# A change to a kernel

A Trainium2 kernel in Tile. Each change is traced through the code before it is run; then its result is given, and at the end why.

## The inputs

From the reference program:

~~~python
D_MODEL = 1024
BATCH = 1
SEQ = 2048
DEPTH = 1
HEAD_DIM = 64
SSM_WIDTH = 3 * D_MODEL // 8
FFT_WIDTH = D_MODEL // 4
ATT_WIDTH = D_MODEL - SSM_WIDTH - FFT_WIDTH
SSM_GROUP = 16
SSM_GROUPS = SSM_WIDTH // SSM_GROUP
SSM_STATE = 64
FFT_HEADS = FFT_WIDTH // HEAD_DIM
N_Q_HEADS = ATT_WIDTH // HEAD_DIM
N_KV_HEADS = 2
GQA_GROUP = N_Q_HEADS // N_KV_HEADS
KV_WIDTH = N_KV_HEADS * HEAD_DIM
IN_WIDTH = SSM_WIDTH + FFT_WIDTH + ATT_WIDTH + 2 * KV_WIDTH
WINDOW = 128
BLOCK = 128
KV_SPAN = 3 * BLOCK
D_FF = ((8 * D_MODEL // 3 + 255) // 256) * 256
DT_MIN = 1e-3
DT_MAX = 1e-1
RMS_EPS = 1e-6
NEG_INF = -1e30
kernel_name = 'hybrid_s5_fnet_swa_convffn_encoder'
_drawn_inputs = setup_inputs
def setup_inputs(seed: int = 0) -> dict:
    key = jax.random.key(seed)
    ks = iter(jax.random.split(key, 32))
    nrm = lambda shape, scale: scale * jax.random.normal(next(ks), shape, jnp.float32)
    L, D, G, P = DEPTH, D_MODEL, SSM_GROUPS, SSM_STATE
    lam_im_base = jnp.pi * jnp.arange(P, dtype=jnp.float32)
    return {
        'x': nrm((BATCH, SEQ, D), 1.0),
        'c': nrm((BATCH, D), 1.0),
        'w_ada': nrm((L, D, 6 * D), 0.5 * D ** -0.5),
        'b_ada': nrm((L, 6 * D), 0.01),
        'g_pre_mix': 1.0 + nrm((L, D), 0.05),
        'g_post_mix': 1.0 + nrm((L, D), 0.05),
        'g_pre_ffn': 1.0 + nrm((L, D), 0.05),
        'g_post_ffn': 1.0 + nrm((L, D), 0.05),
        'w_in': nrm((L, D, IN_WIDTH), D ** -0.5),
        'lam_re': -0.5 + nrm((L, 2, G, P), 0.01),
        'lam_im': lam_im_base + nrm((L, 2, G, P), 0.01),
        'log_dt': jax.random.uniform(next(ks), (L, 2, G), jnp.float32,
                                     minval=math.log(DT_MIN), maxval=math.log(DT_MAX)),
        'b_re': nrm((L, 2, G, P, SSM_GROUP), (2 * SSM_GROUP) ** -0.5),
        'b_im': nrm((L, 2, G, P, SSM_GROUP), (2 * SSM_GROUP) ** -0.5),
        'c_re': nrm((L, G, SSM_GROUP, P), (2 * P) ** -0.5),
        'c_im': nrm((L, G, SSM_GROUP, P), (2 * P) ** -0.5),
        'd_skip': nrm((L, SSM_WIDTH), 1.0),
        'w_glu': nrm((L, SSM_WIDTH, SSM_WIDTH), SSM_WIDTH ** -0.5),
        'w_fft': nrm((L, FFT_HEADS, HEAD_DIM, HEAD_DIM), HEAD_DIM ** -0.5),
        'sink': nrm((L, N_Q_HEADS), 1.0),
        'w_out': nrm((L, D, D), D ** -0.5),
        'w_up': nrm((L, D, 2 * D_FF), D ** -0.5),
        'conv_w': nrm((L, 3, 2 * D_FF), 3 ** -0.5),
        'conv_b': nrm((L, 2 * D_FF), 0.01),
        'w_down': nrm((L, D_FF, D), D_FF ** -0.5),
    }
def setup_inputs(seed=0):
    import zlib
    import numpy as np
    out = dict(_drawn_inputs(seed))
    spreads = {}
    factors = {'b_ada': 3.643,
     'g_post_ffn': 2.819,
     'lam_re': 64.0,
     'log_dt': 24.76,
     'b_re': 22.984,
     'b_im': 23.968,
     'conv_b': 8.0,
     'lam_im': 8.0,
     'c_re': 8.0,
     'c_im': 8.0}
    for name, (base, spread) in spreads.items():
        noise = np.random.default_rng([zlib.crc32(name.encode()), seed]).standard_normal(out[name].shape)
        drawn = base * np.exp(spread * noise) if base else spread * noise
        out[name] = __import__('jax').numpy.asarray(drawn.astype(out[name].dtype))
    for name, factor in factors.items():
        out[name] = (out[name] * factor).astype(out[name].dtype)
    return out
~~~

## The kernel

This version passes the check below. Parts that the changes do not touch are left out, as marked.

~~~python
import math
from contextlib import ExitStack
import numpy as np
import concourse.bass as bass
import concourse.tile as tile
from concourse import mybir
F32 = mybir.dt.float32
F16 = mybir.dt.float16
I32 = mybir.dt.int32
AF = mybir.ActivationFunctionType
ALU = mybir.AluOpType
X = mybir.AxisListType.X
P = 128
T = 2048
KD = 8
NFF = 22
UB = 1028
SW = 256.0
SA = 16.0
ISC = 1.0 / (SW * SA)
DELTA = 8e-6
LOG2E = 1.4426950408889634
MAGIC = 12582912.0
# ... lines 24 to 28 left out
PI_SAFE = 3.1415925
SIN_C = [(-1.0) ** k / math.factorial(2 * k + 1) for k in range(6, 0, -1)]
COS_C = [(-1.0) ** k / math.factorial(2 * k) for k in range(7, 0, -1)]
EXP_C = [1.0 / 5040, 1.0 / 720, 1.0 / 120, 1.0 / 24, 1.0 / 6, 0.5, 1.0]
HI, LO = 0, 1
class Fut:
    def __init__(self):
        self.t, self.val, self.done = 0.0, None, False
    def set(self, t, val=None):
        self.t, self.val, self.done = t, val, True
class Sem:
    def __init__(self, n):
        self.free = [0.0] * n
    def give(self, t, n=1):
        self.free += [t] * n
        self.free.sort()
class Sched:
    def __init__(self):
        self.clk = {}
        self.procs = []
        self.fresh = []
        self.seq = 0
    def spawn(self, gen, prio=0):
        self.seq += 1
        p = [prio, self.seq, gen, None, True]
        self.fresh.append(p)
# ... lines 55 to 72 left out
    def run(self):
        while True:
            moved = True
            while moved:
                moved = False
                while self.fresh:
                    p = self.fresh.pop(0)
                    if self._advance(p, None):
                        self.procs.append(p)
                        self.procs.sort(key=lambda q: (q[0], q[1]))
                    moved = True
                for p in list(self.procs):
                    r = p[3]
                    if r[0] == "w" and r[1].done:
                        val = r[1].t
                    elif r[0] == "acq" and len(r[1].free) >= r[2] + (r[3] if len(r) > 3 else 0):
                        n = r[2]
                        val = r[1].free[n - 1]
# ... lines 91 to 99 left out
            for p in self.procs:
# ... lines 101 to 103 left out
                st = max(self.clk.get(r[0], 0.0), r[2])
                if best is None or st < best[0] - 1e-9:
                    best = (st, p)
            assert best is not None, ("emission is stuck", [(p[1], p[2].__qualname__, p[3]) for p in self.procs])
            st, p = best
            r = p[3]
# ... lines 110 to 112 left out
def cols(ap):
    n = 1
    for d in ap.shape[1:]:
        n *= d
    return n
class Builder:
    UNITS = 48
    PTAGS = {"z": 3, "s": 4, "m": 1}
    LAT = 0.12
    ATT_SLACK = (0.0, 10.0)
    NORM_SLACK = 2.0
    def __init__(self, tc, ctx, A, O):
        self.tc, self.nc, self.A, self.O = tc, tc.nc, A, O
        nc = self.nc
        self.V, self.S, self.G, self.PE, self.SP = nc.vector, nc.scalar, nc.gpsimd, nc.tensor, nc.sync
        self.n = 0
        self.cpool = ctx.enter_context(tc.tile_pool(name="cst", bufs=1))
        self.pool = ctx.enter_context(tc.tile_pool(name="main", bufs=1))
        self.psum = ctx.enter_context(tc.tile_pool(name="ps", bufs=1, space=bass.MemoryType.PSUM))
        self.dram = ctx.enter_context(tc.tile_pool(name="dr", bufs=1, space=bass.MemoryType.DRAM))
        self.sc = Sched()
        self.bank = {k: Sem(n) for k, n in self.PTAGS.items()}
    def nm(self, s):
        self.n += 1
        return f"{s}_{self.n}"
    def u(self, shape, dt=F32):
        full = UB * 4 // (2 if dt == F16 else 4)
        cnt = int(np.prod(shape))
        assert cnt <= full, (shape, dt)
        t = self.pool.tile([P, full], dt, tag="u", name=self.nm("u"), bufs=self.UNITS)
        return self.shape(t[:, :cnt], shape)
    @staticmethod
    def shape(v, shape):
        names = "abcde"[:len(shape)]
        if len(shape) == 1:
            return v
        return v.rearrange(f"p ({' '.join(names)}) -> p {' '.join(names)}", **dict(zip(names, shape)))
    def ps(self, tag):
        return self.psum.tile([P, 512], F32, tag="p" + tag, name=self.nm("ps" + tag), bufs=self.PTAGS[tag])
    def const(self, shape, dt=F32, name="c"):
        return self.cpool.tile(list(shape), dt, name=self.nm(name))
    def dt(self, shape, dt):
        return self.dram.tile(list(shape), dt, name=self.nm("d"))
    def dma(self, t, out, in_, rows=None):
        nbytes = out.shape[0] * cols(out) * (2 if out.dtype == F16 else 4)
        t = yield ("Q", max(0.5, nbytes / 340e3), t)
        self.SP.dma_start(out, in_)
        return t + 2.0
    def act(self, t, out, in_, func, **kw):
        t = yield ("A", 0.2 + 0.00084 * cols(out), t)
        self.S.activation(out, in_, func, **kw)
        return t + self.LAT
    def tt(self, t, out, a, b, op, eng="V"):
        t = yield (eng, 0.07 + (0.00105 if eng == "V" else 0.0022) * cols(out), t)
        (self.V if eng == "V" else self.G).tensor_tensor(out, a, b, op)
        return t + self.LAT
    def ts(self, t, out, a, s1, s2, op0, op1=None, eng="V"):
        t = yield (eng, 0.12 + (0.0008 if eng == "V" else 0.001) * cols(out), t)
        e = self.V if eng == "V" else self.G
        if op1 is None:
            e.tensor_scalar(out, a, s1, s2, op0)
        else:
            e.tensor_scalar(out, a, s1, s2, op0, op1)
        return t + self.LAT
    def stt(self, t, out, a, s, b, op0, op1):
        t = yield ("V", 0.13 + 0.00105 * cols(out), t)
        self.V.scalar_tensor_tensor(out, a, s, b, op0, op1)
        return t + self.LAT
    def cast(self, t, out, a, eng="G"):
        if eng == "G":
            return self.ts(t, out, a, 1.0, 1.0, ALU.mult, ALU.mult, eng="G")
        return self.act(t, out, a, AF.Copy)
    def scan(self, t, out, d0, d1):
        t = yield ("V", 0.1 + 0.00105 * cols(out), t)
        self.V.tensor_tensor_scan(out, d0, d1, 0.0, ALU.mult, ALU.add)
        return t + self.LAT
    def mset(self, t, out, v, eng="V"):
        t = yield (eng, 0.06 + 0.0003 * cols(out), t)
        (self.V if eng == "V" else self.G).memset(out, v)
        return t + self.LAT
    def mm(self, t, ops):
        c = 0.0
        for o, a, b, _, _ in ops:
            n = cols(o)
            c += max(0.426, 0.001676 * n) if a.dtype == F32 else max(0.056, 0.000422 * n)
        t = yield ("PE", c, t)
        for o, a, b, st, sp in ops:
            self.PE.matmul(o, a, b, start=st, stop=sp)
        return t + self.LAT
    def mm3(self, t, out, w, rhs, first=True, last=True):
        (wh, wl), (rh, rl) = w, rhs
        return self.mm(t, [(out, wh, rh, first, False), (out, wl, rh, False, False), (out, wh, rl, False, last)])
    def wstream(self, items, q, lead, raw):
        for (src, n), f in zip(items, q):
            t = yield ("acq", lead, 1)
            tr = yield ("acq", raw, 1)
            wf = self.u([n, P])
            w = self.u([2, n, P], F16)
            t = yield from self.dma(max(t, tr), wf, src.rearrange("p (k m) -> p k m", k=n))
            t = yield from self.act(t, w[:, HI], wf, AF.Copy, scale=SW)
            t = yield from self.stt(t, w[:, LO], wf, SW, w[:, HI], ALU.mult, ALU.subtract)
            raw.give(t)
            f.set(t, w)
    def weights(self, items, lead, raw=2, prio=0):
        q = [Fut() for _ in items]
        ls = Sem(lead)
        self.sc.spawn(self.wstream(items, q, ls, Sem(raw)), prio)
        return q, ls
    def rnorm(self, t, ssq, cn, r, s, slack=0.0):
        tb = yield ("acq", self.bank["m"], 1)
        p = self.ps("m")[:, :cn]
        t = yield from self.mm(max(t + slack, tb), [(p, self.ones, ssq, True, True)])
        t = yield from self.act(t, r, p, AF.Abs_reciprocal_sqrt)
        t = yield from self.act(t, s, r, AF.Square)
        t = yield from self.stt(t, s, p, -0.5, s, ALU.mult, ALU.mult)
        self.bank["m"].give(t)
        t = yield from self.stt(t, r, s, 1.5, r, ALU.add, ALU.mult)
        return t
    def mod_scale(self, slots):
        A = self.A
        self.a1 = self.const([P, 8])
        g16, b1 = self.const([P, 8]), self.const([P, 8])
        one, row = self.const([1, 1]), self.const([1, 512])
        yield from self.mset(0, one, 1.0)
        t = yield ("w", self.f_cst)
        yield from self.ts(t, g16, self.gains[:, 0], SA, None, ALU.mult)
        t0 = yield from self.ts(t, b1, self.bada[:, 8:16], 1.0, None, ALU.add)
        for h in range(2):
            o = slice(4 * h, 4 * h + 4)
            ws = []
            for q in range(4):
                ta = yield ("acq", slots, 1)
                w = self.u([2, 512])
                ta = yield from self.dma(ta, w, A["w_ada0"][h, q].rearrange("p (a b) -> p a b", a=2))
                ws.append((w, ta))
            self.f_ml[h].set(ta)
            tb = yield ("acq", self.bank["s"], 2)
            ps, pc = self.ps("s"), self.ps("s")
            t = max(t0, tb)
            for q, (w, ta) in enumerate(ws):
                t = yield from self.mm(max(t, ta), [(ps[0:1], self.ccol[:, 2 * q + j:2 * q + j + 1], w[:, j],
                                                     q == 0 and j == 0, q == 3 and j == 1) for j in range(2)])
                slots.give(t)
            t = yield from self.act(t, row, ps[0:1], AF.Copy)
            t = yield from self.mm(t, [(pc[:, j:j + 1], row[:, j * P:(j + 1) * P], one, True, True)
                                       for j in range(4)])
            t = yield from self.tt(t, self.a1[:, o], pc[:, 0:4], b1[:, o], ALU.add)
            self.bank["s"].give(t, 2)
            t = yield from self.tt(t, self.a1[:, o], self.a1[:, o], g16[:, o], ALU.mult)
            self.f_a1[h].set(t)
    def mod_shift(self, slots):
        A = self.A
        self.s1, mod = self.const([P, 8]), self.const([P, 8])
        yield ("w", self.f_ml[0])
        self.crep = self.u([1024])
        tc_ = yield from self.dma(0, self.crep, A["c"].to_broadcast([P, 1024]))
        for k in range(8):
            if k == 4:
                yield ("w", self.f_ml[1])
            t = yield ("acq", slots, 1)
            w = self.u([1024])
            t = yield from self.dma(t, w, A["w_ada"][k])
            t = yield ("V", 1.2, max(t, tc_))
            self.V.tensor_tensor_reduce(out=w, in0=w, in1=self.crep, op0=ALU.mult, op1=ALU.add, scale=1.0, scalar=0.0,
                                        accum_out=mod[:, k:k + 1])
            slots.give(t)
            o = slice(k, k + 1)
            t = yield from self.ts(t, self.s1[:, o], mod[:, o], self.bada[:, o], SA, ALU.add, ALU.mult)
            ta = yield ("w", self.f_a1[k // 4])
            self.f_as[k].set(max(t, ta))
    def setup(self):
        A = self.A
# ... lines 285 to 295 left out
    def mod_rest(self):
        A, V = self.A, self.V
        mod = self.const([P, 32])
        yield ("w", self.f_as[7])
        for j in range(32):
            w = self.u([1024])
            t = yield from self.dma(0, w, A["w_ada"][8 + j])
            t = yield ("V", 1.2, t)
            V.tensor_tensor_reduce(out=w, in0=w, in1=self.crep, op0=ALU.mult, op1=ALU.add, scale=1.0, scalar=0.0,
                                   accum_out=mod[:, j:j + 1])
        self.gm, self.a2, self.s2, self.gf = (self.const([P, 8]) for _ in range(4))
        t = yield from self.tt(t, mod, mod, self.bada[:, 16:48], ALU.add)
        yield from self.tt(t, self.gm, mod[:, 0:8], self.gains[:, 1], ALU.mult)
        yield from self.tt(t, self.gf, mod[:, 24:32], self.gains[:, 3], ALU.mult)
        yield from self.ts(t, self.s2, mod[:, 8:16], SA, None, ALU.mult)
        t1 = yield from self.ts(t, self.a2, mod[:, 16:24], 1.0, SA, ALU.add, ALU.mult)
        t = yield from self.tt(t1, self.a2, self.a2, self.gains[:, 2], ALU.mult)
        self.f_modr.set(t)
    def affine_split(self, t, x, r, a, b, hi, lo):
        t = yield from self.stt(t, x, x, a, r, ALU.mult, ALU.mult)
        t = yield from self.act(t, hi, x, AF.Identity, bias=b)
        t = yield from self.stt(t, lo, x, b, hi, ALU.add, ALU.subtract)
        return t
    def affine_split2(self, t, x, r, a, b, hi, lo):
        t = yield from self.tt(t, x, x, r, ALU.mult, eng="G")
        t = yield from self.act(t, hi, x, AF.Identity, scale=a, bias=b)
        t = yield from self.act(t, x, x, AF.Identity, scale=a, bias=b)
        t = yield from self.tt(t, lo, x, hi, ALU.subtract)
        return t
    def norm_x(self, c, slots):
        t0 = yield ("acq", slots, 1)
        if c:
            yield ("w", self.f_as[7])
        xs, tx = [], []
        for q in range(4):
            x = self.u([2, 512])
            tx.append((yield from self.dma(t0, x, self.A["x"][:, 2 * q:2 * q + 2, c * 512:(c + 1) * 512])))
            xs.append(x)
        acc = None
        for q in range(4):
            sq = self.u([2, 512])
            t = yield from self.act(tx[q], sq, xs[q], AF.Square)
            if acc is None:
                acc = sq
            else:
                t = yield from self.tt(t, acc, acc, sq, ALU.add, eng="G" if c and q < 3 else "V")
        t = yield from self.stt(t, acc[:, 0], acc[:, 0], DELTA, acc[:, 1], ALU.add, ALU.add)
        rt = self.u([2, 512])
        tr = yield from self.rnorm(t, acc[:, 0], 512, rt[:, 0], rt[:, 1])
        h = self.h[c] = [[self.u([4, 512], F16) for _ in range(2)] for _ in range(2)]
        for q in range(4):
            for k in (2 * q, 2 * q + 1):
                ta = yield ("w", self.f_as[k])
                ta = yield from (self.affine_split2 if k % 2 else self.affine_split)(
                    max(tr, ta), xs[q][:, k % 2], rt[:, 0], self.a1[:, k:k + 1], self.s1[:, k:k + 1],
                    h[HI][k // 4][:, k % 4], h[LO][k // 4][:, k % 4])
                self.f_h[k][c].set(ta)
        slots.give(ta)
    def hk(self, k, c, sl=slice(None)):
        return tuple(self.h[c][x][k // 4][:, k % 4, sl] for x in range(2))
    def ztile(self, w, tw, c, spare=0):
        t = yield ("acq", self.bank["z"], 1, spare)
        ps = self.ps("z")
        t = max(t, tw)
        for k in range(8):
            th = yield ("w", self.f_h[k][c])
            t = yield from self.mm3(max(t, th), ps, (w[:, HI, k], w[:, LO, k]), self.hk(k, c), k == 0, k == 7)
        return ps, t
    def u_evac(self, t, us, ps, m, c, done):
        t = yield from self.act(t, us[:, :, (c % 2) * 64:(c % 2) * 64 + 64], ps.rearrange("p (k t) -> p t k", t=8),
                                AF.Copy, scale=ISC)
        self.bank["z"].give(t)
        if c % 2 == 1:
            k0 = (c // 2) * 128
            for g in range(8):
                t1 = yield from self.dma(t, self.ud[:, m * 8 + g, k0:k0 + 128].rearrange("(t c) k -> c t k", c=16),
                                         us[16 * g:16 * g + 16])
            if c == 3:
                done.set(t1)
    def zstream(self):
        A = self.A
        order = [0, 1, 2, 9, 5, 6, 7, 8, 3, 4, 6, 7, 8]
        wall, lead = self.weights([(A["w_in"][m], 8) for m in order], 3, 1)
        wq = dict(zip(order[:10], wall))
        self.ud = self.dt([P, 24, 256], F32)
        self.f_ud = [Fut() for _ in range(3)]
        uw = []
        for m in range(3):
            t = yield ("w", wq[m])
            uw.append(wq[m].val)
        for c in range(4):
            if c % 2 == 0:
                us = [self.u([8, P]) for _ in range(3)]
            if c == 0:
                tb = yield ("acq", self.bank["z"], 3)
                pss = [self.ps("z") for _ in range(3)]
                for k in range(8):
                    th = yield ("w", self.f_h[k][0])
                    for m in range(3):
                        t = yield from self.mm3(max(th, tb), pss[m], (uw[m][:, HI, k], uw[m][:, LO, k]),
                                                self.hk(k, 0), k == 0, k == 7)
                for m in range(3):
                    self.sc.spawn(self.u_evac(t, us[m], pss[m], m, c, self.f_ud[m]))
            else:
                for m in range(3):
                    ps, t = yield from self.ztile(uw[m], 0, c)
                    self.sc.spawn(self.u_evac(t, us[m], ps, m, c, self.f_ud[m]))
        lead.give(t, 3)
        self.vd = self.dt([P, 2, 16, P], F16)
        t = yield ("w", wq[9])
        w = wq[9].val
        vn = [self.u([16, P], F16) for _ in range(2)]
        for i in range(0, 16, 4):
            t = yield ("acq", self.bank["z"], 1)
            ps = self.ps("z")
            t = max(t, wq[9].t)
            for j in range(4):
                o = ps[:, j * P:(j + 1) * P]
                tk = slice(j * P, (j + 1) * P)
                for k in range(8):
                    t = yield from self.mm3(t, o, self.hk(k, i // 4, tk), (w[:, HI, k], w[:, LO, k]), k == 0, k == 7)
            self.sc.spawn(self.hl_evac(t, ps.rearrange("p (a b) -> p a b", a=4), vn[HI][:, i:i + 4],
                                       vn[LO][:, i:i + 4], SA * ISC, self.f_v[i // 4]))
        lead.give(t)
        self.sc.spawn(self.store2(self.f_v, vn, [self.vd[:, x] for x in range(2)], self.f_vd))
        self.qd, self.kd = self.dt([3, P, 2, T], F16), self.dt([2, 2, 64, T], F16)
        yield ("w", wq[5])
        st, fs = [self.u([T], F16) for _ in range(2)], [Fut() for _ in range(4)]
        for c in range(4):
            ps, t = yield from self.ztile(wq[5].val, wq[5].t, c)
            sl = slice(c * 512, (c + 1) * 512)
            self.sc.spawn(self.hl_evac(t, ps, st[HI][:, sl], st[LO][:, sl], SA * ISC, fs[c]))
        lead.give(t)
        self.sc.spawn(self.store2(fs, st, [self.kd[j].rearrange("a p t -> (a p) t") for j in range(2)], self.f_k))
        for m in range(3):
            t = yield from self.q_tile(m, wq[6 + m], 0)
            lead.give(t)
        for m in (3, 4):
            yield ("w", wq[m])
            w = wq[m].val
            st = [self.u([1024]) for _ in range(2)]
            fs = [Fut() for _ in range(4)]
            for c in range(4):
                ps, t = yield from self.ztile(w, wq[m].t, c)
                self.sc.spawn(self.f_evac(t, ps, st[c // 2][:, (c % 2) * 512:(c % 2) * 512 + 512], fs[c]))
            lead.give(t)
            self.sc.spawn(self.fold(fs, st, self.f_fold[m - 3]))
        self.sc.spawn(self.zrest(wall[10:], lead), 3)
    def zrest(self, wq, lead):
        for c in range(1, 4):
            for m in range(3):
                t = yield from self.q_tile(m, wq[m], c)
                if c == 3:
                    lead.give(t)
        self.f_z.set(t)
    def q_tile(self, m, wf, c):
        yield ("w", wf)
        st, f = self.u([2, 512], F16), Fut()
        ps, t = yield from self.ztile(wf.val, wf.t, c, 2 if c else 0)
        self.sc.spawn(self.hl_evac(t, ps, st[:, HI], st[:, LO], SA * ISC / 8, f), 2)
        self.sc.spawn(self.store2([f], [st], [self.qd[m, :, :, c * 512:(c + 1) * 512]], self.f_qc[c][m]), 2)
        return t
    def hl_evac(self, t, ps, hi, lo, sc, done, tag="z"):
        t = yield from self.act(t, hi, ps, AF.Copy, scale=sc)
        t = yield from self.stt(t, lo, ps, sc, hi, ALU.mult, ALU.subtract)
        self.bank[tag].give(t)
        done.set(t)
    def store2(self, fs, src, dst, done):
        for f in fs:
            yield ("w", f)
        t = max(f.t for f in fs)
        for s, d in zip(src, dst):
            t1 = yield from self.dma(t, d, s)
        done.set(t1)
    def exp48(self, t, out, x, s, ti, m1=None):
# ... lines 471 to 483 left out
        t = yield from self.stt(t, out, a, 1.0, ti.bitcast(F32), ALU.add, ALU.mult)
        if m1 is not None:
            t = yield from self.ts(t, n, ti.bitcast(F32), -1.0, None, ALU.add)
            t = yield from self.tt(t, a, a, ti.bitcast(F32), ALU.mult)
            t = yield from self.tt(t, m1, a, n, ALU.add)
        return t
    def poly(self, t, out, z, cs):
        t = yield from self.ts(t, out, z, cs[0], None, ALU.mult)
        for c in cs[1:]:
            t = yield from self.stt(t, out, out, c, z, ALU.add, ALU.mult)
        return t
    def cmul(self, t, cr, ci, ar, ai, br, bi, s, eng="V"):
        t = yield from self.tt(t, s, ai, bi, ALU.mult, eng)
        t = yield from self.tt(t, cr, ar, br, ALU.mult, eng)
        t = yield from self.tt(t, cr, cr, s, ALU.subtract, eng)
        t = yield from self.tt(t, s, ai, br, ALU.mult, eng)
        t = yield from self.tt(t, ci, ar, bi, ALU.mult, eng)
        t = yield from self.tt(t, ci, ci, s, ALU.add, eng)
        return t
    def s5_consts(self):
        A = self.A
        M, ADD, SUB = ALU.mult, ALU.add, ALU.subtract
# ... lines 506 to 518 left out
        dt, nr, qr, qi, inv, t0, t1 = (sn[:, i] for i in range(7))
        tw = sn[:, 7:11]
        PR, PI = self.pw[:, 0], self.pw[:, 1]
        c48 = slice(0, 48)
        t = yield from self.exp48(t, dt, ldt, (x0[:, c48], x1[:, c48], x2[:, c48]), smi[:, c48], t0)
        def steps(t, v):
            t = yield from self.tt(t, rr[:, c48], v, dt, M)
            for i, f in ((1, 8.0), (2, 128.0)):
                t = yield from self.ts(t, rr[:, 48 * i:48 * i + 48], rr[:, c48], f, None, M)
            return t
# ... lines 529 to 547 left out
        ends, twp = [], self.u([2, 8, 48])
        for i, tc_, ts_, eng in ((1, t1c, t1s, "V"), (2, t2c, t2s, "G")):
            ends.append(Fut())
            self.sc.spawn(self.phasors(t, tc_, ts_, i, rc, rs, mag, twp[:, i - 1], eng, ends[-1]), 1)
        yield from self.mset(0, PR[:, 0], 1.0)
        yield from self.mset(0, PI[:, 0], 0.0)
# ... lines 554 to 589 left out
        for l, n in ((1, 1), (2, 2), (4, 4)):
            o, i = slice(l + 1, l + 1 + n), slice(1, 1 + n)
            t = yield from self.cmul(t, PR[:, o], PI[:, o], PR[:, i], PI[:, i],
                                     PR[:, l:l + 1].to_broadcast([P, n, 48]),
                                     PI[:, l:l + 1].to_broadcast([P, n, 48]), tw[:, :n])
        t = max(t, tg)
        for f in ends:
            t = max(t, (yield ("w", f)))
        for ts_ in (t1s, t2s):
            t = yield from self.ts(t, ts_, ts_, self.sgn, -1.0, M, M)
        t = yield from self.ts(t, cc[:, 0], cc[:, 0], self.sgn, -1.0, M, M)
        self.t1c, self.t1s, self.t2c, self.t2s = tabs
# ... lines 602 to 604 left out
    def phasors(self, t, tc_, ts_, i, rc, rs, mag, tw8, eng, done):
        M = ALU.mult
        yield from self.mset(0, tc_[:, 0], 1.0)
        yield from self.mset(0, ts_[:, 0], 0.0)
        t = yield from self.ts(t, tc_[:, 1], rc[:, 48 * i:48 * i + 48], 1.0, None, M)
        t = yield from self.ts(t, ts_[:, 1], rs[:, 48 * i:48 * i + 48], 1.0, None, M)
        t = yield from self.ts(t, self.rho[:, i - 1], mag[:, 48 * i:48 * i + 48], 1.0, None, M)
        for l, n in ((1, 1), (2, 2), (4, 4), (8, 7)):
# ... lines 613 to 617 left out
    def s5_prep(self, slots):
        V, S, PE = self.V, self.S, self.PE
        t0 = yield ("w", self.f_s5c)
        for b in range(12):
# ... lines 622 to 624 left out
            PR, PI = self.pw[:, 0], self.pw[:, 1]
# ... lines 626 to 631 left out
            def dsel(tab, d, js):
                v = tab[:, js, 4 * b + d:4 * b + 4:2].rearrange("p j g -> p g j")
                return v.unsqueeze(3).to_broadcast([P, 2, v.shape[2], 16])
            def bsel(tab, d, n):
                return tab[:, 4 * b + d:4 * b + 4:2, :].unsqueeze(2).to_broadcast([P, 2, n, 16])
            def csel(tab, n):
                return tab[:, g0:g0 + 2, :].unsqueeze(2).to_broadcast([P, 2, n, 16])
# ... lines 639 to 695 left out
    def s5_chain(self):
        PE = self.PE
# ... lines 698 to 701 left out
        M, ADD, SUB = ALU.mult, ALU.add, ALU.subtract
        while True:
# ... lines 704 to 711 left out
            XA, XB = self.ps("s"), self.ps("s")
# ... lines 713 to 763 left out
    def f_evac(self, t, ps, dst, done):
        t = yield from self.act(t, dst, ps, AF.Copy, scale=SA * ISC)
        self.bank["z"].give(t)
        done.set(t)
    def fold(self, fs, st, done):
        for f in fs:
            yield ("w", f)
        t = max(f.t for f in fs)
        lo_, hi_ = st
        rev = hi_[:, 1023:0:-1]
        fe, fo, d = self.u([2, 1028], F16), self.u([2, 1028], F16), self.u([1025])
        t1 = yield from self.tt(t, d[:, 1:1024], lo_[:, 1:1024], rev, ALU.subtract)
        yield from self.mset(t, d[:, 0:1], 0.0)
        t = yield from self.tt(t1, lo_[:, 1:1024], lo_[:, 1:1024], rev, ALU.add)
        for src, dst, tt_ in ((d[:, :1024], fo, t1), (lo_, fe, t)):
            t = yield from self.cast(tt_, dst[:, HI, :1024], src)
            t = yield from self.tt(t, dst[:, LO, :1024], src, dst[:, HI, :1024], ALU.subtract)
        t = yield from self.act(t, fe[:, HI, 1024:1025], hi_[:, 0:1], AF.Copy)
        t = yield from self.tt(t, fe[:, LO, 1024:1025], hi_[:, 0:1], fe[:, HI, 1024:1025], ALU.subtract)
        done.set(t, (fe, fo))
    def fft_w(self):
        A = self.A
# ... lines 786 to 807 left out
    def dft_stream(self, q, lead):
        yield ("w", self.f_yd[11])
        yield ("w", self.f_fold[1])
        for j, f in enumerate(q):
            t0 = yield ("acq", lead, 1)
            tb = [self.u([4, 512], F16) for _ in range(2)]
            for x in range(2):
                t = yield from self.dma(t0, tb[x], self.A["dft"][j // 2, j % 2, x].rearrange("p (a b) -> p a b", a=4))
            f.set(t, tb)
# ... lines 817 to 837 left out
        tb = yield ("acq", self.bank["z"], 1)
# ... lines 839 to 846 left out
    def fft(self):
        NS = 16.0 / (SW * SA * 8.0 * math.sqrt(2048.0))
        q, lead = [Fut() for _ in range(4)], Sem(2)
# ... lines 850 to 858 left out
        tb = yield ("acq", self.bank["m"], 1)
# ... lines 860 to 890 left out
        sp = self.const([P, 4], name="spec")
# ... lines 892 to 895 left out
    def dft_evac(self, t, ps, e, par, NS, te, m):
        if par == 0:
            t = yield from self.act(t, e[:, 0], ps, AF.Copy, scale=NS)
        else:
            t = yield from self.stt(max(t, te[m]), e[:, 1], ps, -NS, e[:, 0], ALU.mult, ALU.add)
            t = yield from self.stt(t, e[:, 0], ps, NS, e[:, 0], ALU.mult, ALU.add)
        te[m] = t
        self.bank["z"].give(t)
    def fft_out(self, t, m, ev, sp):
# ... lines 905 to 907 left out
        ADD, SUB = ALU.add, ALU.subtract
# ... lines 909 to 921 left out
    def glu(self):
        A = self.A
        yield ("w", self.f_yd[8])
        wq, lead = self.weights([(A["w_glu"][m], 3) for m in range(3)], 2, 1)
# ... lines 926 to 962 left out
    def glu_out(self, t, ps, i, ys, yo, done):
        sg = self.u([512])
        t = yield from self.act(t, sg, ps, AF.Sigmoid, scale=ISC)
        self.bank["z"].give(t)
        src = ys[i // 2][:, 2 * (i % 2):2 * (i % 2) + 2].rearrange("p a b -> p (a b)")
        t = yield from self.stt(t, sg, src, SA, sg, ALU.mult, ALU.mult)
        v = sg.rearrange("p (t k) -> p k t", t=2)
        oh, ol = (yo[x].rearrange("p (k t) -> p k t", t=8)[:, :, 2 * i:2 * i + 2] for x in range(2))
        t = yield from self.cast(t, oh, v)
        t = yield from self.tt(t, ol, v, oh, ALU.subtract)
        done.set(t)
    def att_setup(self):
        deps = self.f_qc[0] + [self.f_k, self.f_vd]
        for f in deps + [self.f_yssm[1]]:
            yield ("w", f)
        A = self.A
        self.bias = [self.u([2, 384]) for _ in range(3)]
        self.sink = self.const([P, 6])
        t = yield from self.dma(0, self.sink, A["sink"])
        yield from self.ts(t, self.sink, self.sink, 256.0, None, ALU.mult)
        for i in range(3):
            t = yield from self.dma(0, self.bias[i], A["bias"][:, 2 * i:2 * i + 2])
        self.f_att.set(max([t] + [f.t for f in deps]))
    def att(self, worker):
        V, PE, SP = self.V, self.PE, self.SP
        for hb in range(8):
# ... lines 989 to 996 left out
            if worker == 0:
# ... lines 998 to 1002 left out
                Q, K, VV = self.u([6, 256], F16), self.u([2, 2, 512], F16), self.u([2, 4, P], F16)
# ... lines 1004 to 1017 left out
            Q, K, VV = self.f_q[hb].val
# ... lines 1019 to 1023 left out
            st = self.cpool.tile([P, 6, 6], F32, tag="soft", name=self.nm("st"), bufs=4)
# ... lines 1025 to 1087 left out
    def presplit(self):
        self.wod = self.dt([8, P, 2048], F16)
        wq, lead = self.weights([(self.A["w_out"][m], 8) for m in range(8)], 1, 1)
        for m in range(8):
            t = yield ("w", wq[m])
            t = yield from self.dma(t, self.wod[m], wq[m].val.rearrange("p a b c -> p (a b c)"))
            lead.give(t)
        self.f_wod.set(t)
    def wo_stream(self, q, lead):
        yield ("w", self.f_wod)
        yield ("w", self.f_yssm[2])
        for f in q:
            t = yield ("acq", lead, 1)
            w = self.u([2, 8, P], F16)
            t = yield from self.dma(max(t, self.f_wod.t), w.rearrange("p a b c -> p (a b c)"), self.wod[q.index(f) % 8])
            f.set(t, w)
    def proj(self):
# ... lines 1105 to 1107 left out
        lead = Sem(3)
        self.sc.spawn(self.wo_stream(q, lead))
        tail = Sem(1)
        for c in range(4):
# ... lines 1112 to 1124 left out
            def rhs(k):
                if k < 5:
                    return yc[k // 2][:, k % 2, HI], yc[k // 2][:, k % 2, LO]
                return self.yatt[c][HI][:, k - 5], self.yatt[c][LO][:, k - 5]
# ... lines 1129 to 1141 left out
            self.sc.spawn(self.post(c, fs, ys, acc, tail))
    def proj_evac(self, t, ps, y, acc, m, fs):
        t1 = yield from self.act(t, y, ps, AF.Copy, scale=ISC)
        tp = 0.0
        if m:
            tp = yield ("w", fs[m - 1])
        t = yield from self.act(max(t, tp), acc[:, min(m, 1)], ps, AF.Square, scale=ISC)
        self.bank["z"].give(t)
        if m == 0:
            t = yield from self.ts(t, acc[:, 0], acc[:, 0], DELTA, None, ALU.add)
        else:
            t = yield from self.tt(t, acc[:, 0], acc[:, 0], acc[:, 1], ALU.add)
        fs[m].set(max(t, t1))
    def post(self, c, fs, ys, acc, tail):
        A = self.A
        sl = slice(c * 512, (c + 1) * 512)
        yield ("w", self.f_modr)
        xs, tx = [], []
        def load(q):
            x = self.u([2, 512])
            tx.append((yield from self.dma(0, x, A["x"][:, 2 * q:2 * q + 2, sl])))
            xs.append(x)
# ... lines 1164 to 1169 left out
        acc = self.u([2, 512])
# ... lines 1171 to 1198 left out
    PIECES = ((0, 1), (1, 1), (2, 2))
    def ffn(self):
        A = self.A
# ... lines 1202 to 1205 left out
        for _ in self.PIECES:
            items += [(A["w_up"][i, s], 8) for i in range(NFF) for s in range(2)]
            items += [(A["w_down"][m][:, 1024 * j:1024 * j + n * P], n) for m in range(8) for j, n in ((0, 8), (1, 8), (2, 6))]
        wq, lead = self.weights(items, 6, 2)
        wq = iter(wq)
        self.bi = 0
        for c0, nc_ in self.PIECES:
# ... lines 1213 to 1215 left out
            else:
                h2 = []
                for c in range(c0, c0 + nc_):
                    th = yield ("w", self.f_h2[c])
                    t_ = [[self.u([4, 512], F16) for _ in range(2)] for _ in range(2)]
                    for x in range(2):
                        for j in range(2):
                            th = yield from self.dma(self.f_h2[c].t, t_[x][j],
                                                     self.h2d[x][:, 4 * j:4 * j + 4, (c - 1) * 512:c * 512])
                    h2.append(t_)
            gs = [Fut() for _ in range(NFF)]
            gt = []
            pairs = Sem(4 - nc_)
            for i in range(NFF):
# ... lines 1230 to 1237 left out
                for s in range(2):
                    f = next(wq)
                    tw = yield ("w", f)
                    w = f.val
                    for q in range(nc_):
                        tag = self.next_bank(nc_)
                        tb = yield ("acq", self.bank[tag], 1)
                        ps = self.ps(tag)
                        t = max(tb, tw, th)
                        for k in range(8):
                            t = yield from self.mm3(t, ps, (w[:, HI, k], w[:, LO, k]),
                                                    (h2[q][HI][k // 4][:, k % 4], h2[q][LO][k // 4][:, k % 4]),
                                                    k == 0, k == 7)
                        bk.append((t, tag, ps))
                    lead.give(t)
                self.sc.spawn(self.ffn_act(c0, nc_, i, bk, g, gs[i], pairs))
            yield from self.ffn_down(c0, nc_, gs, wq, lead)
    def next_bank(self, nc_):
        self.bi += 1
        return "s" if nc_ == 1 else "zszszss"[self.bi % 7]
    @staticmethod
    def piece(c0, nc_):
        t0 = max(512 * c0 - 1, 0)
        t1 = 512 * (c0 + nc_) - 1
        return t0, (T if t1 == T - 1 else t1) - t0
    def ffn_act(self, c0, nc_, i, bk, g, done, pairs):
        NT = self.piece(c0, nc_)[1]
# ... lines 1265 to 1267 left out
        for s in range(2):
# ... lines 1269 to 1271 left out
            else:
                U = self.u([UB])
# ... lines 1274 to 1292 left out
            t = yield from self.stt(t, c[:, :NT], U[:, 2:2 + NT], cw[:, ch, 2:3], c[:, :NT], ALU.mult, ALU.add)
            tt_.append(c)
            tms.append(t)
        gl = tt_[0][:, :NT]
        t = yield from self.act(tms[0], gl, gl, AF.Gelu_apprx_tanh)
# ... lines 1298 to 1302 left out
    def ffn_down(self, c0, nc_, gs, wq, lead):
        NT = self.piece(c0, nc_)[1]
# ... lines 1305 to 1307 left out
        for m in range(8):
            w = []
            tw = 0.0
            for j in range(3):
                f = next(wq)
                t = yield ("w", f)
                tw = max(tw, t)
                w.append(f.val)
            if nc_ == 2:
                y, sq = self.u([UB]), self.u([UB])
            else:
                if m % 2 == 0:
                    y2 = self.u([2, 514])
                y, sq = y2[:, m % 2], self.u([514])
            ys.append(y)
            bk = []
            for q0, qn in chunks:
                tag = self.next_bank(nc_)
                tb = yield ("acq", self.bank[tag], 1)
                ps = self.ps(tag)
                t = max(tb, tw)
                for k in range(NFF):
                    yield ("w", gs[k])
                    g = gs[k].val
                    t = yield from self.mm3(max(t, gs[k].t), ps[:, :qn],
                                            (w[k // 8][:, HI, k % 8], w[k // 8][:, LO, k % 8]),
                                            (g[:, HI, q0:q0 + qn], g[:, LO, q0:q0 + qn]), k == 0, k == NFF - 1)
                bk.append((t, tag, ps, q0, qn))
            lead.give(t, 3)
            self.sc.spawn(self.down_evac(bk, y, sq, ssq, m, fs))
        self.sc.spawn(self.ffn_out(c0, nc_, chunks, fs, ys, ssq))
    def down_evac(self, bk, y, sq, ssq, m, fs):
        tp = 0.0
        if m:
            tp = yield ("w", fs[m - 1])
        for t, tag, ps, c0, cn in bk:
            o = slice(c0, c0 + cn)
            yield from self.act(t, y[:, o], ps[:, :cn], AF.Copy, scale=ISC)
            t = yield from self.act(t, sq[:, o], ps[:, :cn], AF.Square, scale=ISC)
            self.bank[tag].give(t)
            if m == 0:
                t = yield from self.ts(t, ssq[:, o], sq[:, o], DELTA, None, ALU.add)
            else:
                t = yield from self.tt(max(t, tp), ssq[:, o], ssq[:, o], sq[:, o], ALU.add)
        fs[m].set(t)
    def ffn_out(self, c0, nc_, chunks, fs, ys, ssq):
# ... lines 1354 to 1359 left out
        for m in range(8):
            x1 = self.u([UB])
            tx = yield from self.dma(0, x1[:, :NT], self.x1d[:, m, t0:t0 + NT])
            y = ys[m]
            t = yield from self.tt(tr, y[:, :NT], y[:, :NT], rr[:, :NT], ALU.mult)
            t = yield from self.stt(max(t, tx), y[:, :NT], y[:, :NT], self.gf[:, m:m + 1], x1[:, :NT],
                                    ALU.mult, ALU.add)
            yield from self.dma(t, self.O["out"][m * P:(m + 1) * P, t0:t0 + NT], y[:, :NT])
    def build(self):
        F = lambda n: [Fut() for _ in range(n)]
        self.f_par = Fut()
        self.f_cst, self.f_as, self.f_ml, self.f_a1 = Fut(), F(8), F(2), F(2)
        self.h = {}
        self.f_h = [F(4) for _ in range(8)]
        self.f_v, self.f_fold, self.f_yfft, self.f_yssm = F(4), F(2), F(2), F(3)
        self.f_qc = [F(3) for _ in range(4)]
        self.f_k = Fut()
        self.f_vd, self.f_z, self.f_s5c, self.f_s5q, self.f_cw, self.f_att, self.f_modr, self.f_wod = F(8)
        self.f_yd, self.f_q, self.f_ya, self.f_h2 = F(12), F(8), F(16), F(4)
        self.s5q, self.s5end, self.yatt = [], False, {}
        sp = self.sc.spawn
        sp(self.setup())
        xslots = Sem(3)
        sp(self.norm_x(0, xslots))
        adas = Sem(12)
        sp(self.mod_scale(adas))
        sp(self.mod_shift(adas))
        for c in range(1, 4):
            sp(self.norm_x(c, xslots))
        sp(self.s5_consts(), 1)
        sp(self.s5_prep(Sem(3)), 1)
        for _ in range(3):
            sp(self.s5_chain(), 1)
        sp(self.zstream(), 2)
        sp(self.mod_rest(), 4)
        sp(self.late(), 3)
        self.sc.run()
    def late(self):
        sp = self.sc.spawn
        yield ("w", self.f_ud[2])
        sp(self.presplit(), 4)
        sp(self.fft_w(), 4)
        sp(self.fft(), 2)
        sp(self.glu(), 2)
        sp(self.att_setup(), 1)
        self.ycd = self.dt([P, 5, 2, T], F16)
        sp(self.att(0), 1)
        sp(self.att(1), 1)
        sp(self.proj(), 2)
        sp(self.ffn(), 3)
def _tables():
    t = np.arange(P)
# ... lines 1412 to 1427 left out
        tt = 2 * (128 * np.arange(4)[None, :] + t[:, None]) + par
# ... lines 1429 to 1438 left out
    alt = (SW * np.where(n % 2 == 0, 1.0, -1.0)).astype(np.float16)[None, :]
    return dict(bias=bias, ident=ident, perm=perm, sgn=sgn, cd=cd, dft=dft.reshape(2, 2, 2, P, 2048), spc=spc, alt=alt)
def _layout(i):
    c = np.ascontiguousarray
# ... lines 1443 to 1452 left out
    kt = lambda w, m: c(w.reshape(w.shape[0] // P, P, m, P).transpose(2, 1, 0, 3)).reshape(m, P, -1)
    w = a["w_in"][0]
    heads = lambda base: [np.concatenate([np.arange(base + 64 * h, base + 64 * h + 64) for h in (j, j + 3)]) for j in range(3)]
    cols = np.concatenate([np.arange(640), np.arange(1024, 1152)] + heads(640) + [np.arange(1152, 1280)])
    o["w_in"] = kt(w[:, cols], 10)
    rows = np.concatenate([np.arange(640)] + heads(640))
    o["w_out"] = kt(a["w_out"][0][rows], 8)
# ... lines 1460 to 1478 left out
def _program(arrs):
    import concourse.bacc as bacc
    nc = bacc.Bacc("TRN2", target_bir_lowering=False, num_devices=1)
    A = {k: nc.dram_tensor(k, v.shape, mybir.dt.from_np(v.dtype), kind="ExternalInput").ap() for k, v in arrs.items()}
    O = {"out": nc.dram_tensor("out", (1024, T), F32, kind="ExternalOutput").ap()}
    with tile.TileContext(nc) as tc:
        with ExitStack() as ctx:
            Builder(tc, ctx, A, O).build()
    if not nc.is_finalized():
        nc.finalize()
    return nc
def kernel(**inputs):
    from concourse.bass_utils import run_bass_kernel_spmd
    arrs = {**_layout(inputs), **_tables()}
    nc = _program(arrs)
    res = run_bass_kernel_spmd(nc, [arrs], core_ids=[0])
    out = np.asarray(res.results[0]["out"])
    return np.ascontiguousarray(out.T).reshape(1, T, 1024)
~~~

## The check

Each version is built for the chip and then run in the instruction-level simulator with its race detector on. The run must end, and the outputs must be finite and agree with the reference within bounds. A version can fail by a data race, a semaphore race, a deadlock, NaN or inf, wrong values, a read of memory that it has not written, or a refusal by the build. The simulator fills memory that was never written with NaN and refuses most reads of bytes that still belong to an earlier tile. Tile gives a tile its slot at its first write; tiles of one tag take their slots in the order in which the code first writes them, while other ready work may be reordered; a deadlock over slots is found when the kernel is built.

## Change 1, to the kernel above

~~~diff
--- before.py
+++ after.py
@@ -246,8 +246,8 @@
                 ta = yield from self.dma(ta, w, A["w_ada0"][h, q].rearrange("p (a b) -> p a b", a=2))
                 ws.append((w, ta))
             self.f_ml[h].set(ta)
-            tb = yield ("acq", self.bank["s"], 2)
-            ps, pc = self.ps("s"), self.ps("s")
+            tb = yield ("acq", self.bank["z"], 2)
+            ps, pc = self.ps("z"), self.ps("z")
             t = max(t0, tb)
             for q, (w, ta) in enumerate(ws):
                 t = yield from self.mm(max(t, ta), [(ps[0:1], self.ccol[:, 2 * q + j:2 * q + j + 1], w[:, j],
@@ -257,7 +257,7 @@
             t = yield from self.mm(t, [(pc[:, j:j + 1], row[:, j * P:(j + 1) * P], one, True, True)
                                        for j in range(4)])
             t = yield from self.tt(t, self.a1[:, o], pc[:, 0:4], b1[:, o], ALU.add)
-            self.bank["s"].give(t, 2)
+            self.bank["z"].give(t, 2)
             t = yield from self.tt(t, self.a1[:, o], self.a1[:, o], g16[:, o], ALU.mult)
             self.f_a1[h].set(t)
     def mod_shift(self, slots):
@@ -331,14 +331,14 @@
             x = self.u([2, 512])
             tx.append((yield from self.dma(t0, x, self.A["x"][:, 2 * q:2 * q + 2, c * 512:(c + 1) * 512])))
             xs.append(x)
-        acc = None
+        sq, ts_ = [], []
         for q in range(4):
-            sq = self.u([2, 512])
-            t = yield from self.act(tx[q], sq, xs[q], AF.Square)
-            if acc is None:
-                acc = sq
-            else:
-                t = yield from self.tt(t, acc, acc, sq, ALU.add, eng="G" if c and q < 3 else "V")
+            sq.append(self.u([2, 512]))
+            t = yield from self.act(tx[q], sq[q], xs[q], AF.Square)
+            if q % 2:
+                ts_.append((yield from self.tt(t, sq[q - 1], sq[q - 1], sq[q], ALU.add, eng="G" if c and q == 1 else "V")))
+        acc = sq[0]
+        t = yield from self.tt(max(ts_), acc, acc, sq[2], ALU.add)
         t = yield from self.stt(t, acc[:, 0], acc[:, 0], DELTA, acc[:, 1], ALU.add, ALU.add)
         rt = self.u([2, 512])
         tr = yield from self.rnorm(t, acc[:, 0], 512, rt[:, 0], rt[:, 1])
@@ -353,9 +353,9 @@
         slots.give(ta)
     def hk(self, k, c, sl=slice(None)):
         return tuple(self.h[c][x][k // 4][:, k % 4, sl] for x in range(2))
-    def ztile(self, w, tw, c, spare=0):
-        t = yield ("acq", self.bank["z"], 1, spare)
-        ps = self.ps("z")
+    def ztile(self, w, tw, c, spare=0, tag="z"):
+        t = yield ("acq", self.bank[tag], 1, spare)
+        ps = self.ps(tag)
         t = max(t, tw)
         for k in range(8):
             th = yield ("w", self.f_h[k][c])
@@ -364,7 +364,7 @@
     def u_evac(self, t, us, ps, m, c, done):
         t = yield from self.act(t, us[:, :, (c % 2) * 64:(c % 2) * 64 + 64], ps.rearrange("p (k t) -> p t k", t=8),
                                 AF.Copy, scale=ISC)
-        self.bank["z"].give(t)
+        self.bank["s"].give(t)
         if c % 2 == 1:
             k0 = (c // 2) * 128
             for g in range(8):
@@ -372,11 +372,8 @@
                                          us[16 * g:16 * g + 16])
             if c == 3:
                 done.set(t1)
-    def zstream(self):
-        A = self.A
-        order = [0, 1, 2, 9, 5, 6, 7, 8, 3, 4, 6, 7, 8]
-        wall, lead = self.weights([(A["w_in"][m], 8) for m in order], 3, 1)
-        wq = dict(zip(order[:10], wall))
+    def ustream(self):
+        wq, lead = self.weights([(self.A["w_in"][m], 8) for m in range(3)], 3, 1)
         self.ud = self.dt([P, 24, 256], F32)
         self.f_ud = [Fut() for _ in range(3)]
         uw = []
@@ -387,8 +384,8 @@
             if c % 2 == 0:
                 us = [self.u([8, P]) for _ in range(3)]
             if c == 0:
-                tb = yield ("acq", self.bank["z"], 3)
-                pss = [self.ps("z") for _ in range(3)]
+                tb = yield ("acq", self.bank["s"], 3)
+                pss = [self.ps("s") for _ in range(3)]
                 for k in range(8):
                     th = yield ("w", self.f_h[k][0])
                     for m in range(3):
@@ -398,9 +395,14 @@
                     self.sc.spawn(self.u_evac(t, us[m], pss[m], m, c, self.f_ud[m]))
             else:
                 for m in range(3):
-                    ps, t = yield from self.ztile(uw[m], 0, c)
+                    ps, t = yield from self.ztile(uw[m], 0, c, tag="s")
                     self.sc.spawn(self.u_evac(t, us[m], ps, m, c, self.f_ud[m]))
-        lead.give(t, 3)
+    def zstream(self):
+        A = self.A
+        yield ("w", self.f_h[7][0])
+        order = [9, 5, 6, 7, 8, 3, 4, 6, 7, 8]
+        wall, lead = self.weights([(A["w_in"][m], 8) for m in order], 3, 1)
+        wq = dict(zip(order[:7], wall))
         self.vd = self.dt([P, 2, 16, P], F16)
         t = yield ("w", wq[9])
         w = wq[9].val
@@ -440,7 +442,7 @@
                 self.sc.spawn(self.f_evac(t, ps, st[c // 2][:, (c % 2) * 512:(c % 2) * 512 + 512], fs[c]))
             lead.give(t)
             self.sc.spawn(self.fold(fs, st, self.f_fold[m - 3]))
-        self.sc.spawn(self.zrest(wall[10:], lead), 3)
+        self.sc.spawn(self.zrest(wall[7:], lead), 3)
     def zrest(self, wq, lead):
         for c in range(1, 4):
             for m in range(3):
@@ -1390,6 +1392,7 @@
         sp(self.s5_prep(Sem(3)), 1)
         for _ in range(3):
             sp(self.s5_chain(), 1)
+        sp(self.ustream(), 1)
         sp(self.zstream(), 2)
         sp(self.mod_rest(), 4)
         sp(self.late(), 3)
~~~

### Trace

1. The hunks, in order.
- `mod_scale`: `ps, pc` move from PSUM tag "ps" (4 slots) to "pz" (3 slots); the acquire moves to `bank["z"]`.
- `mod_scale`: the `give(t, 2)` moves to `bank["z"]`.
- `norm_x`: four live `sq` tiles of tag "u" summed as a tree; the engines are G or V.
- `ztile`: new argument `tag`, default "z".
- `u_evac`: gives `bank["s"]`.
- `zstream` splits; `ustream` gets its own `weights(..., 3, 1)` over m = 0..2.
- `ustream` at c == 0: three banks of tag "ps".
- `ustream` at c > 0: `tag="s"`; `lead.give(t, 3)` goes; the new `zstream` waits on `f_h[7][0]` and streams ten items.
- `zrest(wall[7:], lead)`.
- `build` spawns `ustream` at priority 1.

2. Is the new sum in `norm_x` the same quantity? q = 0: Square into `sq[0]`. q = 1: Square into `sq[1]`, then `sq[0] += sq[1]`. q = 2: Square into `sq[2]`. q = 3: Square into `sq[3]`, then `sq[2] += sq[3]`. After the loop `acc = sq[0]` and `acc += sq[2]`. All four terms enter once, so only the rounding order changes. Each tile is written whole, [P, 2, 512], by its Square before any add reads it. `ts_` holds two times, so `max(ts_)` is defined.

3. Engines for those adds. The G add happens at c > 0, q == 1, on SBUF tiles only. The V adds have two SBUF inputs. The Trainium skill, "VectorE: DVE Perf Modes", warns of a hang when such inputs start in different quadrants. Every `u` tile is `[P, full]` from partition 0, so both inputs start in quadrant 0. The G write of `sq[0]` and the V read of it are a plain tile dependency, which Tile orders.

4. Do bank acquires and gives balance per tag? `mod_scale`: takes 2 of "z", gives 2, for h = 0 and h = 1; 3 exist. `ustream`: takes 3 "s" at c = 0 and 1 "s" in each of 9 `ztile` calls, 12 in all. It spawns 12 `u_evac`, each giving one "s". `u_evac` has no other printed caller. `hl_evac` and `f_evac` still give "z" to `ztile` calls with the default tag. The counts match.

5. Can `ustream` and `mod_scale` block each other? `ustream` holds 3 banks while it waits on `f_h[k][0]`, which needs `f_as[k]`, which needs `f_a1[k // 4]`, which `mod_scale` sets. Had both used "s", 3 held of 4 would leave 1 against a need of 2. The line `("acq", self.bank["z"], 2)` puts `mod_scale` on the other tag. Can `zstream` take "z" first? Its first yield is `yield ("w", self.f_h[7][0])`, and `f_h[7][0]` follows `f_as[7]`, which follows `f_a1[1]`, set after the second `give(t, 2)`. Other "z" users are spawned in `late`, after `f_ud[2]`. That cycle does not form.

6. Does slot order on "pz" stay sound? First writes: `ps`(h0), `pc`(h0), `ps`(h1), then `pc`(h1), the fourth tile on 3 slots. It needs `ps`(h0) released; its last reader is `self.act(t, row, ps[0:1], AF.Copy)`, emitted before the give. The V tiles of `zstream` then follow, each behind an acquire whose token was given after the last read of an earlier tile was emitted. The eight accumulating matmuls open with `q == 0 and j == 0` as start, and the four `pc` columns are each start and stop, so no stale written-bit matters in the new banks.

7. `ustream` now shares "ps" with `s5_chain` (`XA, XB = self.ps("s"), self.ps("s")`). The acquire lines of `s5_chain` and `s5_prep` are left out. What the printed lines show: `ustream` at c = 0 leaves one token free, and from c = 1 on needs one at a time; its matmuls wait only on `f_h` and `wq`, which no S5 process sets. A chain holding all four tokens while waiting on `f_ud` would starve it, but no printed line does that. At c = 0 the three accumulation groups sit in three separate [P, 512] fp32 tiles, one 2 KiB bank each, each started at `k == 0`.

8. Names moved to `ustream`: `self.ud` and `self.f_ud`. `self.weights` is an ordinary call, so both assignments run at the first advance, before the first yield. `fresh.pop(0)` advances in spawn order; `ustream` takes the place `zstream` had, after `s5_chain` and before `late`, whose `self.f_ud[2]` therefore exists. Writers of `ud`: c = 1 gives k0 = 0, c = 3 gives k0 = 128, for m·8 + g = 0..23, covering [P, 24, 256]. `done.set` comes at c == 3 after the eight DMAs.

9. Lead tokens. `ustream`: 3 items, `Sem(3)`, so no give is needed; the dropped `lead.give(t, 3)` only served later items. `zstream`: `order[:7]` = 9, 5, 6, 7, 8, 3, 4, all the keys used (`wq[9]`, `wq[5]`, `wq[6 + m]`, `wq[3]`, `wq[4]`). Items 9, 5, 6 use the 3 initial tokens; the gives after 9, 5, 6, 7, 8, 3, 4 admit 7, 8, 3, 4, 6, 7, 8. Ten acquires meet 3 + 7 tokens. `wall[7:]` = 6, 7, 8, indexed m = 0..2 in `zrest`, and its third item is admitted by the give after m = 4, just before the spawn.

10. Does tag "u" (48 slots) run out? No semaphore counts units, so this is the open pressure point. Changes: `norm_x` can hold four `sq` rather than about two, up to three chunks in flight by `xslots`; and `zstream` now holds up to 3 split weights plus 1 raw, `vn` (2) and `st` (2) while `uw` (3) and `us` (3) still live. A count during c = 1..3: `h` up to 16, `xs` up to 12, `sq` and `rt` a few, `crep` 1, the u side 6 or more, the z side up to 8. The S5 tables are in left-out lines, so the total cannot be formed. A full pool stalls a first write; it deadlocks only if the release depends, directly or through other waiting work, on that write. `sq[1]` and `sq[3]` die at the add emitted right after their Square, raw weights die at `raw.give`, and `mod_rest` tiles die at their reduce. No printed cycle follows, though the margin is smaller.

11. PE order. Matmuls of the two streams interleave, but in different tags, hence different banks. `ztile` waits on `f_h[k][c]`; the V loop reads `self.hk(k, i // 4, tk)` with no such wait.

12. That V loop relied on the u loop having waited on every `f_h[k][c]`; those waits left with `ustream`. `zstream` now waits only for chunk 0. Trip i = 0 is covered. Trip i = 4 reads `self.h[1]`, i = 12 reads `self.h[3]`. `norm_x(3)` cannot begin until `xslots` (3 tokens) gets the give from `norm_x(0)`, which comes just after `f_h[7][0]` is set. From then it needs four DMAs, Squares, `rnorm` and eight splits. `zstream` needs one weight load (about 1.5 + 2 µs plus two casts), then 32 `mm3` of about 0.17 µs per trip, so 5.4 µs per trip. Chunks 1 and 2 only start at `f_as[7]`, about when chunk 0's last split runs, and 16 splits of roughly 1.7 µs or more contend with S5 work. Trip i = 4 is emitted about 11 µs in. Emission of the reads thus very probably precedes the writes of `h[c]`: either `self.h[c]` is not yet assigned, a KeyError during `build()`, or tiles are read before their first write.

13. Weighing. Steps 2 to 9 close; step 10 is possible only. Step 12 is the fault: nothing printed guards the V loop's `hk` for c > 0. Chunk 1's `self.h[1]` is likely assigned by 11 µs, with late k unwritten, but that error surfaces at best in the run, while `self.h[3]` needs chunk 3's loads and `rnorm` behind two chunks of queued work by about 22 µs. A read of an unwritten tile, which has no slot until written, or a missing key would stop the build first. The forecast is a failure while building, with an unwritten read in the simulator next.

Verdict before the run: the build refuses it (chance of passing: 10 in 100).

### Result

The version read memory that it had not written, or went out of bounds.

~~~text
RuntimeError: Attempt to read data for sbuf tensor u_112_516 (id: 104) accessed memory that's potentially conflicting with
  - u_39_115 (line 142, 
~~~

## Trying a fix

Step 12 found this fault. The message, cut after "line 142", names `u_112_516`, likely an `h` tile, read while its bytes still belong to `u_39_115`. The V loop must wait on `f_h[k][i // 4]` before each `hk` read; `ztile`, the other printed reader, already waits.

~~~diff
--- before.py
+++ after.py
@@ -416,5 +416,6 @@
                 tk = slice(j * P, (j + 1) * P)
                 for k in range(8):
-                    t = yield from self.mm3(t, o, self.hk(k, i // 4, tk), (w[:, HI, k], w[:, LO, k]), k == 0, k == 7)
+                    th = yield ("w", self.f_h[k][i // 4])
+                    t = yield from self.mm3(max(t, th), o, self.hk(k, i // 4, tk), (w[:, HI, k], w[:, LO, k]), k == 0, k == 7)
             self.sc.spawn(self.hl_evac(t, ps.rearrange("p (a b) -> p a b", a=4), vn[HI][:, i:i + 4],
                                        vn[LO][:, i:i + 4], SA * ISC, self.f_v[i // 4]))
~~~

Each V matmul is now emitted after both split writes of its `h` slice, so no slice is read unwritten. While waiting, `zstream` holds one "z" bank, but `norm_x` takes only "m", so no bank cycle forms. The remaining risk is tag "u": three loaded weights, a raw one and `vn` live longer beside `uw`, `us`, `h` and left-out S5 tiles, and 48 slots may not suffice. A pass is likelier than not. Chance of passing: 66 in 100.

The patched version passed the check.

The run confirms the cause and the added wait; the patched version was not run on a chip. The patch cures the fault and keeps both streams, giving up only V matmuls emitted ahead of `h`. "the other printed reader" is false: `ustream` calls `self.hk(k, 0)` itself, after its wait. "a raw one" is false: the fourth item blocks on `lead` before acquiring `raw`. Naming left-out S5 tiles was a guess.

## Why change 1 failed

The deciding rule comes from the code and the message: futures fix emission order, Tile draws dependencies from it, and the simulator refuses bytes still owned by an earlier tile. Before the change, the u loop's waits on every `f_h[k][c]` preceded the V loop in the same generator. A chip would be harmed too (not run): with no dependency on the later write, the matmul folds stale bytes into `vn`.

The trace in hindsight. Step 12 found the cause; step 13 ranked its forms wrongly. It says "A read of an unwritten tile, which has no slot until written, or a missing key would stop the build first." Two things were assumed.

First, that a tile read too early is wholly unwritten, although step 13 itself grants chunk 1 "late k unwritten" and still ranks that form second. `h[HI][k // 4][:, k % 4]` shows four slices per tile, so the first split gives it a slot and later slices hold old bytes. The refusal was also a guess about the builder.

Second, the timing. Step 12's "5.4 µs per trip" omits `return t + self.LAT`: each chained `mm3` costs 3 × 0.056 + 0.12 = 0.288 in the emission model, so 32 take 9.2 µs. After about 6 µs of weight load, trip i = 4 starts near 15 µs and i = 12 near 34 µs, not 11 and 22, before `ustream`'s matmuls delay PE further. `norm_x` assigns `self.h[c]` after its `rnorm` and before its splits, so the KeyError was possible at best, and the unwritten read deserved first rank.

The pool pressure of step 10 did not deadlock: the patched version built and passed.

To carry over. When one emission generator is split into two, list the waits that leave with the moved block and check each remaining read for a wait of its own. Where a tile is filled slice by slice, a read emitted after the first slice's write but before its own slice's can build, and then meet a previous tile's bytes or NaN at run time.
